# A change to a kernel

A Trainium2 kernel in Tile. Each change is traced through the code before it is run; then its result is given, and at the end why.

## The inputs

From the reference program:

~~~python
D_MODEL = 1024
BATCH = 1
SEQ = 512
DEPTH = 1
D_MIX = D_MODEL
N_GROUPS = 4
GROUP_W = D_MIX // N_GROUPS
A_HEADS = 4
A_QK_DIM = GROUP_W // A_HEADS // 2
A_V_DIM = 2 * A_QK_DIM
B_HEADS = 4
B_HEAD_DIM = GROUP_W // B_HEADS
MOBA_BLOCK = 256
MOBA_TOPK = 3
C_HEADS = 4
C_V_DIM = GROUP_W // C_HEADS
C_K_DIM = C_V_DIM // 2
GLA_RANK = 16
GLA_TAU = 16.0
GLA_CHUNK = 64
D_WIDTH = GROUP_W
D_BLOCKS = 4
D_BLOCK_DIM = D_WIDTH // D_BLOCKS
CONV_W = 4
LRU_C = 8.0
N_EXPERTS = 32
TOP_K = 4
D_FF = D_MODEL
SWIGLU_ALPHA = 1.702
SWIGLU_LIMIT = 7.0
MOE_BLOCK = 128
Q_BLOCK = 128
EPS = 1e-6
A_Q = A_HEADS * 2 * A_QK_DIM
A_K = A_HEADS * 2 * A_QK_DIM
A_V = A_HEADS * A_V_DIM
B_Q = GROUP_W
B_K = GROUP_W
B_V = GROUP_W
C_Q = C_HEADS * C_K_DIM
C_K = C_HEADS * C_K_DIM
C_V = C_HEADS * C_V_DIM
C_G = GLA_RANK
C_R = C_HEADS * C_V_DIM
D_X = D_WIDTH
D_G = D_WIDTH
D_IN = A_Q + A_K + A_V + B_Q + B_K + B_V + C_Q + C_K + C_V + C_G + C_R + D_X + D_G
DEPTH_2 = 2
NSA_HEADS = 8
N_SELECT = 16
def setup_inputs(seed=0):
    out = dict(first_inputs(seed))
    for name, value in second_inputs(seed + 1).items():
        if name != "x":
            out[name + "_2"] = value
    return out
def setup_inputs(seed=0):
    import zlib
    import numpy as np
    out = dict(_drawn_inputs(seed))
    spreads = {}
    factors = {'a_q_gain': 6.613,
     'a_k_gain': 6.739,
     'a_lam_q1': 2.844,
     'a_lam_k1': 4.531,
     'a_lam_q2': 200.0,
     'b_q_gain': 8.0,
     'b_k_gain': 8.0,
     'c_b_g': 6.244,
     'c_out_gain': 6.771,
     'd_b_a': 8.0,
     'd_b_x': 8.0,
     'router_b': 4.732,
     'exp_b_up': 8.0,
     'exp_b_down': 8.0,
     'cmp_pos_k_2': 7.894,
     'mla_q_norm_2': 8.0,
     'mla_kv_norm_2': 3.315,
     'nsa_out_norm_2': 4.198,
     'mla_out_norm_2': 4.234,
     'mlp_norm_2': 2.885}
    for name, (base, spread) in spreads.items():
        noise = np.random.default_rng([zlib.crc32(name.encode()), seed]).standard_normal(out[name].shape)
        drawn = base * np.exp(spread * noise) if base else spread * noise
        out[name] = __import__('jax').numpy.asarray(drawn.astype(out[name].dtype))
    for name, factor in factors.items():
        out[name] = (out[name] * factor).astype(out[name].dtype)
    return out
~~~

## The kernel

This version passes the check below. Parts that the changes do not touch are left out, as marked.

~~~python
from collections import deque
from contextlib import ExitStack
from types import SimpleNamespace
import numpy as np
import concourse.bass as bass
import concourse.tile as tile
from concourse import mybir
from concourse.bass import ds
F32 = mybir.dt.float32
F32R = mybir.dt.float32r
BF = mybir.dt.bfloat16
I32 = mybir.dt.int32
# ... lines 13 to 137 left out
class K:
    def __init__(self, tc, I, out, consts, consts2=None):
        self.tc, self.nc, self.I, self.out = tc, tc.nc, I, out
# ... lines 141 to 146 left out
    def nm(self, s):
        self.uid += 1
        return f"{s}_{self.uid}"
    def pool(self, stack, name, bufs=1, space=None, side=None):
# ... lines 151 to 217 left out
    def mixer(self):
        nc, I = self.nc, self.I
# ... lines 220 to 222 left out
        xp = self.pool(x2st, "xr2", side="right")
# ... lines 224 to 241 left out
        nm = self.nm
# ... lines 243 to 254 left out
        todo, slot = [], [0]
# ... lines 256 to 266 left out
        with self.tc.manual_schedule():
# ... lines 268 to 274 left out
            x = xp.tile([128, NT, D], F32, name="x_in", tag="x")
# ... lines 276 to 635 left out
            gsd = xp.tile([128, 2, D], F32, name="gsd", tag="gs")
            gsx = xp.tile([128, D], F32, name="gsx", tag="gs2")
# ... lines 638 to 685 left out
            scr = xp.tile([128, NT, D], F32, name="scr", tag="x")
# ... lines 687 to 747 left out
            gs = xp.tile([128, 2, D], F32, name="gs", tag="gs")
            gs2 = xp.tile([128, D], F32, name="gs2", tag="gs2")
# ... lines 750 to 960 left out
            x = xp.tile([128, NT, D], F32, name="xr", tag="x")
# ... lines 962 to 966 left out
            R.x1, R.g2b, R.gs2, R.G2, R.SH2, R.gp, R.xp = x, g2b, gs2, G2, SH2, gp, xp
# ... lines 968 to 1024 left out
        nc, I = self.nc, self.I
# ... lines 1026 to 1091 left out
                lambda: V.max(R.mx[:, i], l),
                lambda: V.max_index(R.ix[:, i], R.mx[:, i], l),
                lambda: V.tensor_copy(R.ixf[:, i], R.ix[:, i, 0:4]),
                lambda: V.tensor_tensor(R.oh4[:, i % 2], bc(self.c("iota32")[:, None, :], [128, 4, NE]),
                                        bc(R.ixf[:, i, :, None], [128, 4, NE]), op=ALU.is_equal),
                lambda: V.tensor_reduce(R.msk_b[:, i], R.oh4[:, i % 2].rearrange("p j e -> p e j"), axis=AX.X, op=ALU.max)]
        def pos(i):
            pp = bank("SSMU"[i])
            MM(pp[:, :NE], R.lt_b, R.msk_b[:, i], start=True, stop=i == 0)
            for q in range(i):
                MM(pp[:, :NE], R.ones_b, R.msk_b[:, q], start=False, stop=q == i - 1)
            pt[i] = pp
        def place(i):
            V.scalar_tensor_tensor(R.pos1[:, i, 0:NE], pt[i][:, :NE], 1.0, R.msk_b[:, i], op0=ALU.add, op1=ALU.mult)
        def rst(i):
            return self.rstd_ops(R.rs[:, i:i + 2], R.ssq[:, i:i + 2], D)
        def together(*chains):
            for n in range(max(len(c) for c in chains)):
                for c in chains:
                    if n < len(c):
                        c[n]()
        a(0)
        g(0)
        a(1)
        g(1)
        b(0)
        a(2)
        g(2)
        c(0)
        together(rst(0))
        a(3)
        g(3)
        b(1)
        c(1)
        h2(0)
        h2(1)
        b(2)
        together(rst(2), top(0), top(1))
        lo(0)
        lo(1)
        c(2)
        b(3)
        pos(0)
        pos(1)
        c(3)
        h2(2)
        lo(2)
        place(0)
        place(1)
        h2(3)
        together(top(2), top(3))
        pos(2)
        pos(3)
        lo(3)
        place(2)
        place(3)
        for i in range(NT):
            put(i)
        for i in range(NT):
            keep(i)
    def gates(self, R):
        nc = self.nc
        V, ACT = nc.vector, nc.scalar.activation
        V.tensor_tensor(R.lg, R.lg, bc(R.mx[:, :, 0:1], [128, NT, NE]), op=ALU.subtract)
        ACT(R.gd, R.lg, AF.Exp)
        V.tensor_mul(R.gd, R.gd, R.msk_b)
        V.tensor_reduce(R.gsum, R.gd, axis=AX.X, op=ALU.add)
        V.reciprocal(R.gsum, R.gsum)
        V.tensor_mul(R.gd, R.gd, bc(R.gsum[:, :, None], [128, NT, NE]))
        V.tensor_copy(R.aux[:, :, :, 2], R.gd)
        V.tensor_sub(R.aux[:, :, :, 3], R.gd, R.aux.bitcast(F32)[:, :, :, 2])
    def moe(self, R):
        tc, nc, I = self.tc, self.nc, self.I
        V, G = nc.vector, nc.gpsimd
        st = ExitStack()
        hsc, xacc, g2b, gd, pos1, aux, msk_b = R.hsc, R.xacc, R.g2b, R.gd, R.pos1, R.aux, R.msk_b
        iota, ident = self.c("iota1"), self.ident
        self.wp = self.pool(self.ctx, "wt")
        wu = I["exp_w_up"][0].rearrange("e (p k) f -> e p k f", k=KT)
        wd = I["exp_w_down"][0].rearrange("e (p k) f -> e p k f", k=KT)
# ... lines 1172 to 1177 stand in the diff
            units += [(r, "u", k) for k in range(8)]
            if r >= 1:
                units += [(r - 1, "d", k) for k in range(4)]
            if r == LAST - 1:
                units += [(r, "d", k) for k in range(4)]
# ... lines 1183 to 1189 stand in the diff
        own = self.wp2.tile([128, 2048], F32, name="wr0", tag="wr0")
        xr = self.xrow.rearrange("p i d -> p (i d)")
        ring = [b[:, h * 2048:(h + 1) * 2048] for b in (big[0], big[1], xr) for h in range(2)] + [own]
        ring = [ring[6]] + ring[:6]
        slot, before, last = {}, {}, [-1] * 7
        for u in range(NU):
            n = min(range(7 if u < NU - 8 else 5), key=lambda j: last[j])
            slot[u], before[u], last[n] = ring[n], last[n], u
        done = [0, 0]
        def pump(most=AHEAD):
            while done[0] < min(NU, most) and before[done[0]] < done[1]:
                load(done[0])
                done[0] += 1
        reg = {}
        def fetch(dst, e, t, k, cols):
            if not isinstance(e, int):
                e = ds(e, 1)
            w = lambda v: v if isinstance(e, int) else v.rearrange("a p k f -> (a p) k f")
            if t == "u" and not cols:
                s = w(wu[e, :, k:k + 1])
                d = dst.rearrange("p (k f) -> p k f", k=1)
            elif t == "u":
                c, h = divmod(k, 2)
                for s_ in range(2):
                    nc.sync.dma_start(dst.rearrange("p (k s f) -> p k s f", k=4, s=2)[:, :, s_],
                                      w(wu[e, :, 4 * h:4 * h + 4, s_ * D + c * 256:s_ * D + c * 256 + 256]))
                return
            elif not cols:
                s = w(wd[e, :, 2 * k:2 * k + 2])
                d = dst.rearrange("p (k f) -> p k f", k=2)
            else:
                n, h = divmod(k, 2)
                s = w(wd2[e, :, 4 * h:4 * h + 4, n * 512:(n + 1) * 512])
                d = dst.rearrange("p (k f) -> p k f", k=4)
            nc.sync.dma_start(d, s)
        def load(u):
            e, t, k = units[u]
            if e >= J0 and (t, k) == ("u", 0):
                reg[e] = nc.sync.value_load(ordi[0:1, e:e + 1], min_val=0, max_val=NE - 1)
            raws[u] = slot[u]
            fetch(slot[u], reg.get(e, e), t, k, e in COLS)
        nset = [0]
        def split_of(raw, cut=CUT):
            p, n = (self.wp3, 2) if nset[0] % 3 else (self.wp2, 1)
            nset[0] += 1
            w = p.tile([128, 2, 2 * D], F32R, name=self.nm("ws"), tag="ws", bufs=n)
            wh, wl = w[:, 0], w[:, 1]
            nc.scalar.activation(wh, raw, AF.Copy)
            for E, s in ((G, slice(cut, 2 * D)), (V, slice(0, cut))):
                if s.start < s.stop:
                    E.tensor_sub(wl[:, s], raw[:, s], wh.bitcast(F32)[:, s])
            return wh, wl
        def split(u):
            sp2[u] = split_of(raws.pop(u), CUTD if u >= SPLIT and units[u - SPLIT][1] == "d" else CUT)
            done[1] = u + 1
        b_raw, d_raw = slot[6][:, 0:D], slot[6][:, D:D + 512]
        with tc.manual_schedule():
            pump(6)
            for i in range(4):
                s = slice(32 * i, 32 * i + 32)
                nc.sync.dma_start(b_raw[s], I["exp_b_up"][0][:, i // 2 * D:i // 2 * D + D])
                nc.sync.dma_start(d_raw[s], I["exp_b_down"][0][:, i // 2 * 512:i // 2 * 512 + 512])
            rt = ExitStack()
            hp = self.pool(rt, "rtr")
            self.wp3 = self.wp2
            split(0)
            R.router(hp)
            rt.close()
        R.rst.close()
        R.x2st.close()
        self.wp3 = self.pool(st, "wt3")
        kp = self.pool(st, "moek")
        xp = self.pool(st, "moex")
        ps_u = self.pool(st, "psu", space=PSUM)
        ps_d = self.pool(st, "psd", space=PSUM)
        ps_t = self.pool(st, "pst", space=PSUM)
        h2h, h2l = R.h2h, R.h2l
        mst = ExitStack()
        mp = self.pool(mst, "moew", side="right")
        T = lambda: ps_t.tile([128, 512], F32, name=self.nm("pt"), tag="t", bufs=2)
        idx = kp.tile([128, NE + 1], I32, name="idx")
        gsl = kp.tile([128, NE + 1], F32, name="gsl")
        bup = kp.tile([128, D], F32R, name="bup")
        id2 = kp.tile([128, NE], F32R, name="id2")
        bdn = kp.tile([128, 512], F32R, name="bdn")
        def bias():
            for b, r in ((bup, b_raw), (bdn, d_raw)):
                nc.scalar.activation(b, r, AF.Copy)
                for q in (1, 3):
                    s = slice(32 * q, 32 * q + 32)
                    G.tensor_sub(b[s], r[s], b.bitcast(F32)[s])
            for q in range(4):
                s = slice(32 * q, 32 * q + 32)
                G.tensor_copy(id2[s], ident[s, s])
        sl = {}
        def slots(e, part):
            if part == 0:
                oh = xp.tile([128, NT, 128], F32R, name=self.nm("oh"), tag="oh", bufs=2)
                for i in range(NT):
                    V.tensor_scalar(oh[:, i], iota, pos1[:, i, e:e + 1], None, op0=ALU.is_equal)
                sl[e] = [oh, None]
            if part == 1:
                sl[e][1] = pa = ps_d.tile([128, 512], F32, name=self.nm("pa"), tag="d", bufs=2)
                for i in range(NT):
                    nc.tensor.matmul(pa[:, 0:4], sl[e][0][:, i], aux[:, i, e if e < NE else PX], start=i == 0, stop=i == NT - 1)
            if part == 2:
                self.slot_row(R.gp, sl[e][1], idx[:, e:e + 1])
            if part == 3:
                V.tensor_reduce(gsl[:, e:e + 1], sl[e][1][:, 2:4], axis=AX.X, op=ALU.add)
        def gather(e, part=None):
            if not on_pe(e):
                if part in (None, 2):
                    xg[e] = xp.tile([128, D], F32, name=self.nm("xg"), tag="xg")
                    G.indirect_dma_start(out=xg[e], out_offset=None, in_=hsc[:, :],
                                         in_offset=bass.IndirectOffsetOnAxis(ap=idx[:, e:e + 1], axis=0))
            elif part in (None, 0):
                gather_pe(e, sl[e][0])
        def gather_pe(e, oh, mid=None):
            xg[e] = xp.tile([128, D], F32, name=self.nm("xg"), tag="xg")
            for n in range(2):
                s = lambda v: v.rearrange("p (a n k) -> p n a k", n=2, k=4)[:, n]
                pg = T()
                po = pg.rearrange("p (a k) -> p a k", k=4)
                for i in range(NT):
                    nc.tensor.matmul(po, oh[:, i], s(h2h[:, i]), start=i == 0, stop=False)
                    nc.tensor.matmul(po, oh[:, i], s(h2l[:, i]), start=False, stop=i == NT - 1)
                nc.scalar.activation(xg[e][:, n * 512:(n + 1) * 512], pg, AF.Copy)
                if mid and n == 0:
                    mid()
        def halves(v, k):
            return v.rearrange("p (n a k) -> p n a k", n=2, k=4)[:, k // 4, :, k % 4]
        def xsplit(e):
            xT[e] = self.tsplit(xp, ps_t, xg.pop(e), "v" if e in (1, VX) else "x", *[halves] * on_pe(e))
        def scatter_rows(oh, name):
# ... lines 1324 to 1330 stand in the diff
            s = slice(n * 512, (n + 1) * 512)
            yh = xp.tile([128, 2, 512], F32R, name=self.nm("yh"), tag="v" + "hl"[n])
            nc.scalar.activation(yh[:, 0], y, AF.Copy)
            V.tensor_sub(yh[:, 1], y, yh.bitcast(F32)[:, 0])
            for i in range(NT):
                for q in range(2):
                    nc.tensor.matmul(banks[i], ohT[:, i * 128:(i + 1) * 128], yh[:, q], start=q == 0, stop=q == 1)
                V.tensor_add(self.xrow[:, i, s], banks[i], self.xrow[:, i, s])
        def bias_mm(out, e, b, s, c, stop=True):
            q = slice(64 * s, 64 * s + 64)
            sel = bc(id2[q, e:e + 1], [64, 128]) if isinstance(e, int) else e[q]
            nc.tensor.matmul(out, sel, b[q, c], start=False, stop=stop)
        def mm_up(e, pu, k, w, sel):
            wh, wl = w
            xh, xl = xT[e]
            for n in range(4):
                s = slice(n * 512, (n + 1) * 512)
                self.mm3(pu[n // 2][:, n % 2], (xh[:, k], xl[:, k]), (wh[:, s], wl[:, s]), k == 0, False)
            if k == 7:
                for n in range(4):
                    bias_mm(pu[n // 2][:, n % 2], sel, bup, n // 2, slice(n % 2 * 512, n % 2 * 512 + 512))
        def mm_down(e, pd, k, w, sel):
            wh, wl = [t.rearrange("p (j f) -> p j f", j=2) for t in w]
            ah, al = aT[e]
            for j in range(2):
                kk = k * 2 + j
                for n in range(2):
                    s = slice(n * 512, (n + 1) * 512)
                    self.mm3(pd[n], (ah[:, kk], al[:, kk]), (wh[:, j, s], wl[:, j, s]), kk == 0, False)
            if k == 3:
                for n in range(2):
                    bias_mm(pd[n], sel, bdn, n, slice(0, 512))
        def new_pu(e=""):
            return [ps_u.tile([128, 2, 512], F32, name=self.nm(f"pu{e}"), tag="u", bufs=2) for _ in range(2)]
        def new_pd():
            return [ps_d.tile([128, 512], F32, name=self.nm("pd"), tag="d", bufs=2) for _ in range(2)]
        def mm(u):
            e, t, k = units[u]
            w = sp2.pop(u)
            if t == "u" and e not in COLS:
                if k == 0:
                    pus[e] = new_pu(e)
                mm_up(e, pus[e], k, w, e)
            elif t == "u":
                c, h = divmod(k, 2)
                if h == 0:
                    pus[e] = ps_u.tile([128, 2, 2, 256], F32, name=self.nm(f"pu{e}"), tag="u", bufs=2)
                wh, wl = [v.rearrange("p (k s f) -> p k s f", k=4, s=2) for v in w]
                for n, b in enumerate(COLS[e]):
                    pu = pus[e][:, :, n]
                    xh, xl = xT[b]
                    for k4 in range(4):
                        kk = 4 * h + k4
                        for s in range(2):
                            self.mm3(pu[:, s], (xh[:, kk], xl[:, kk]), (wh[:, k4, s], wl[:, k4, s]), kk == 0 and n == 0, False)
                    if h:
                        for s in range(2):
                            bias_mm(pu[:, s], e, bup, s, slice(c * 256, (c + 1) * 256), b == COLS[e][-1])
                if h and c < 3:
                    ev["late"] = lambda: swiglu_cols(e, c)
                elif h:
                    swiglu_cols(e, c)
            elif e not in COLS:
                if k == 0:
                    pds[e] = new_pd()
                mm_down(e, pds[e], k, w, e)
            else:
                n, h = divmod(k, 2)
                wh, wl = [v.rearrange("p (k f) -> p k f", k=4) for v in w]
                for b in COLS[e]:
                    if h == 0:
                        pds[b] = ps_d.tile([128, 512], F32, name=self.nm("pd"), tag="d", bufs=2)
                    ah, al = aT[b]
                    for k4 in range(4):
                        kk = 4 * h + k4
                        self.mm3(pds[b], (ah[:, kk], al[:, kk]), (wh[:, k4], wl[:, k4]), kk == 0, False)
                    if h:
                        bias_mm(pds[b], e, bdn, n, slice(0, 512))
        def swiglu_cols(e, c):
            if c == 0:
                for b, tag in zip(COLS[e], ("ll", "gg")):
                    act[b] = mp.tile([128, D], F32, name=self.nm("ll"), tag=tag)
                ev["t"] = mp.tile([128, 4, 256], F32, name=self.nm("sgc"), tag="sg")
# ... lines 1414 to 1426 left out
        def swiglu(e, part):
            if part == 0:
                pu = pus.pop(e)
                gg = mp.tile([128, D], F32, name=self.nm("gg"), tag="gg")
                ll = mp.tile([128, D], F32, name=self.nm("ll"), tag="ll")
                sg = mp.tile([128, D], F32, name=self.nm("sg"), tag="sg")
# ... lines 1433 to 1443 left out
        def asplit(e):
            aT[e] = self.tsplit(xp if e == VX else mp, ps_t, act.pop(e), "v" if e == VX else "a",
                                *[lambda v, k: v[:, k * 128:(k + 1) * 128]] * (e in COLS or e == VX))
        def asplit_cols(e, ks):
            if e not in aT:
                aT[e] = [mp.tile([128, KT, 128], F32R, name=self.nm("a"), tag="a" + q) for q in "hl"]
# ... lines 1450 to 1457 left out
        def fin_half(e, n):
            if n == 0:
                p, tag = (xp, "xg") if e == VX else (mp, "ye")
                ye[e] = p.tile([128, D], F32, name=self.nm("ye"), tag=tag)
            s = slice(n * 512, (n + 1) * 512)
            pd = pds[e] if e in COLS or e == VX else pds[e][n]
# ... lines 1464 to 1542 left out
        with tc.manual_schedule():
# ... lines 1544 to 1548 left out
            for u, (e, t, k) in enumerate(units):
# ... lines 1550 to 1568 left out
                if t == "u":
                    if k == 0 and 2 <= e < LAST:
                        fin(e - 2)
                        if e - 2 == PX:
                            fin(VX)
                    if k == 0 and e == LAST:
                        fin(e - 1)
                    if k == 4 and e == LAST:
                        for i in range(NT):
                            nc.sync.dma_start(self.xrow[:, i], xacc[i * 128:(i + 1) * 128, :])
                    if k == (1 if e in COLS else 2) and 1 <= e < LAST:
                        asplit(e - 1)
                        if e - 1 == PX:
                            asplit(VX)
                    if (e, k) == (PX - 1, 1):
                        xsplit(VX)
                        gather(PX, 2)
                    if e == PX - 2 and k == 0:
                        slots(VX, 0)
                    if e == PX - 2 and k == 7:
                        for i in range(1, 4):
                            slots(VX, i)
                    if e + 2 < NE and k in (3, 5, 6):
                        slots(e + 2, {3: 0, 5: 1, 6: 2}[k])
                        if k == 6:
                            slots(e + 2, 3)
                            if e + 2 == LAST:
                                ev["ohT"] = scatter_rows(sl[LAST][0], "ohT")
                else:
                    if e < LAST - 1 and k < 3 and e + 1 not in COLS:
                        swiglu(e + 1, k)
                    if (e, k) == (LAST - 1, 0):
# ... lines 1601 to 1609 left out
                    if (e + 3, k) == (PX, 3):
                        gather(VX, 0)
                if (e, t, k) == (LAST, "u", 6):
                    asplit_cols(e, range(0, 4))
                if (e, t) == (LAST, "d") and k < 2:
                    asplit_cols(e, range(4 + 2 * k, 6 + 2 * k))
                mm(u)
                if t == "d" and e in COLS and e != LAST and k % 2:
                    for b in COLS[e]:
                        fin_half(b, k // 2)
                if (e, t) == (LAST, "d") and k % 2:
                    if k == 1:
                        ev["y"] = mp.tile([128, D], F32, name="yl", tag="ye")
                    n = k // 2
                    own_rows(ev["y"], pds[LAST], gsl[:, LAST:LAST + 1], n)
                    ev[n] = ev["y"][:, n * 512:(n + 1) * 512]
                if (e, t, k) == (LAST, "d", 2):
                    combine(ev["ohT"], ev[0], 0, [v[:, i] for v in new_pu() for i in range(2)])
# ... lines 1628 to 1631 left out
            combine(ev["ohT"], ev[1], 1, [T(), T()] + new_pd())
        nv = nc.values_load(nx[0:1, 0:1], min_val=0, max_val=NX)
        with tc.For_i(0, nv, 1):
            oh = xp.tile([128, NT, 128], F32R, name="ohx", tag="oh", bufs=2)
            gx = gsl[:, VX:VX + 1]
            selx, ei = self.extra_rows(mp, ps_t, oh, gx, SimpleNamespace(xs1=xs1, xst=xst, xen=xen, cnt=cnt, gd=gd))
            s = nc.sync.value_load(ei[0:1, 0:1], min_val=0, max_val=NE - 1)
            gather_pe("x", oh)
            xT["x"] = self.tsplit(xp, ps_t, xg.pop("x"), "x", halves)
            pus["x"] = new_pu()
            for t, k in [("u", k) for k in range(8)] + [("d", k) for k in range(4)]:
# ... lines 1643 to 1647 left out
                if k == 0:
                    for i in range(3):
                        swiglu("x", i)
                    aT["x"] = self.tsplit(mp, ps_t, act.pop("x"), "a")
                    pds["x"] = new_pd()
                mm_down("x", pds["x"], k, w, selx)
            ohT = scatter_rows(oh, "ohT")
            y = mp.tile([128, D], F32, name="yx", tag="ye")
            pu = [v[:, i] for v in new_pu() for i in range(2)]
            for n in range(2):
                own_rows(y, pds["x"][n], gx, n)
                combine(ohT, y[:, n * 512:(n + 1) * 512], n, pu)
# ... lines 1660 to 1665 left out
    def extra_rows(self, pool, ps, oh, gx, Q):
# ... lines 1667 to 1688 left out
        for i in range(NT):
            V.tensor_scalar(oh[:, i], self.c("iota1"), v[:, i, 0:1], None, op0=ALU.is_equal)
        pa = ps.tile([128, 512], F32, name=self.nm("pxa"), tag="t", bufs=2)
        for i in range(NT):
            nc.tensor.matmul(pa[:, 0:2], oh[:, i], ax[:, i], start=i == 0, stop=i == NT - 1)
# ... lines 1694 to 1855 left out
        nc, I, ps = self.nc, self.I, self.ps
# ... lines 1857 to 1875 left out
        todo, slot = [], [0]
# ... lines 1877 to 2319 left out
        nc, I = self.nc, self.I
# ... lines 2321 to 2352 left out
        nc, I = self.nc, self.I
# ... lines 2354 to 2395 left out
    def tsplit(self, mp, ps, src, tag, cols=lambda v, k: v[:, k::KT]):
        nc = self.nc
        h = mp.tile([128, KT, 128], F32R, name=self.nm(tag + "h"), tag=tag + "h", bufs=1)
        l = mp.tile([128, KT, 128], F32R, name=self.nm(tag + "l"), tag=tag + "l", bufs=1)
# ... lines 2400 to 2416 left out
    I = {n: nc.dram_tensor("in_" + n, a.shape, mybir.dt.from_np(a.dtype), kind="ExternalInput").ap()
         for n, a in arrays.items()}
# ... lines 2419 to 2426 left out
~~~

## The check

Each version is built for the chip and then run in the instruction-level simulator with its race detector on. The run must end, and the outputs must be finite and agree with the reference within bounds. A version can fail by a data race, a semaphore race, a deadlock, NaN or inf, wrong values, a read of memory that it has not written, or a refusal by the build. The simulator fills memory that was never written with NaN and refuses most reads of bytes that still belong to an earlier tile. Tile gives a tile its slot at its first write; tiles of one tag take their slots in the order in which the code first writes them, while other ready work may be reordered; a deadlock over slots is found when the kernel is built.

## Change 1, to the kernel above

~~~diff
--- before.py
+++ after.py
@@ -1172,6 +1172,7 @@
         wd2 = I["exp_w_down"][0].rearrange("e (k p) f -> e p k f", k=KT)
         PX, J0, LAST, VX = 16, 6, NE - 1, NE
         COLS = {0: (0,), PX: (PX, VX), LAST: (LAST,)}
+        DMA = [e for e in range(4, LAST) if e % 2 == 0 or e in (15, 17, 21)]
         xg, xT, aT, act, pus, pds, raws, sp2, ye = {}, {}, {}, {}, {}, {}, {}, {}, {}
         units = []
         for r in range(NE):
@@ -1183,7 +1184,7 @@
         units = [u for n, u in enumerate(units) if u not in units[:n]] + [(LAST, "d", k) for k in range(4)]
         NU = len(units)
         AHEAD, SPLIT, CUT, CUTD, XS, GA, XA = 9, 2, 1536, 1152, 1, 4, 5
-        on_pe = lambda e: e < 4 or e in (VX, LAST) or e % 2 == 1 and e not in (15, 17, 21)
+        on_pe = lambda e: e not in DMA
         self.xrow = self.wp.tile([128, NT, D], F32, name="xrow", tag="X")
         big = [self.wp.tile([128, 4096], F32, name=self.nm("wr"), tag="wr", bufs=2) for _ in range(2)]
         self.wp2 = self.pool(st, "wt2")
@@ -1324,7 +1325,7 @@
             pt = T()
             for i in range(NT):
                 nc.tensor.transpose(pt[:, i * 128:(i + 1) * 128], oh.bitcast(F32)[:, i], ident)
-            t = xp.tile([128, 512], F32R, name=self.nm(name), tag="oh", bufs=2)
+            t = mp.tile([128, 512], F32R, name=self.nm(name), tag="ohT")
             nc.scalar.activation(t, pt, AF.Copy)
             return t
         def combine(ohT, y, n, banks):
~~~

### Trace

1. The hunks in order.
 - Hunk 1 adds a Python list `DMA`, built from `range(4, LAST)`; it names no buffer.
 - Hunk 2 rewrites `on_pe` as `e not in DMA`; it steers `gather` and `xsplit`, hence `xg`, `xT`, the `ps_t` banks and the indirect DMA.
 - Hunk 3 moves the `scatter_rows` tile, `[128, 512]` F32R, from `xp` tag `"oh"` (two slots) to `mp` tag `"ohT"` (the pool's default count).

2. Hunk 1, values. N_EXPERTS is 32, and the pairing of `idx` width `NE + 1` with `VX = NE` gives LAST = 31, VX = 32. `range(4, 31)` yields 4 to 30. Kept are 4, 6, ..., 30 and 15, 17, 21. The line stands after `LAST` is assigned, so nothing is read unbound. The printed part of `moe` has no other use of the name `DMA`.

3. Hunk 2: is any expert moved to the other path?
 - e = 0 to 3: old true by `e < 4`; new true, below the range.
 - e = 4: old false (even); new false.
 - e = 5: old true; new true.
 - e = 15, 17, 21: old false; new false.
 - e = 16 (PX): false in both.
 - e = 30: false in both.
 - e = 31: old true by `LAST`; new true, since the range stops at 30.
 - e = 32: old true by `VX`; new true, out of range.
 The truth table is identical, so the layouts written by `gather_pe` still meet `halves` in `xsplit`. The loop's `"x"` calls `gather_pe` and `tsplit` directly and never reaches `on_pe`.

4. Hunk 3, existence of the pool. `mp = self.pool(mst, "moew", side="right")` is opened before `scatter_rows` is defined. The first call comes at `e + 2 == LAST` with k = 6, so e = 29. `mp` is still used by `mp.tile(... name="yx", tag="ye")` inside `For_i`, so it is open for both calls. The variable is a closure name, valid when called.

5. Slot order for the main phase. Does the sole `"ohT"` slot block anything? The first tile is written by `nc.scalar.activation(t, pt, AF.Copy)` at e = 29, and read by `combine(ev["ohT"], ev[0], 0, ...)` and `combine(ev["ohT"], ev[1], 1, ...)` at the end of LAST. No other printed tile uses that tag, and no second one is requested between them. No wait cycle forms.

6. Slot order inside the loop. Each pass makes one `"oh"` tile, `ohx`, then one `"ohT"` tile. The `ohT` write follows the last main-phase `combine`, which is the previous owner's last reader. Within a pass, both n = 0 and n = 1 read `ohT` before the next pass writes it. Tile's dependency on the released slot, and the loop's back edge, order that rewrite.

7. The abandoned `"oh"` slot. In the old code the third tile after slots(30) and slots(31) took the slot of expert 30. Now `ohx` comes next and takes it. Expert 30's one-hot is read by its `pa` matmuls and expert 31's also by `gather_pe` and the transposes, all issued before the loop. Only waits on past readers are involved.

8. Operands. The new tile has the same shape, dtype and 128 partitions, and still begins at partition 0. ScalarE reads PSUM `pt` and writes SBUF; the PE reads `ohT[:, i * 128:(i + 1) * 128]` as stationary operand. All 512 columns are written by one activation before any read. PSUM use is unchanged.

9. Space. The new tag costs 512 × 4 = 2048 bytes per partition, while `"oh"` stays at two slots of 2048. Visible parts in KiB: `xrow` 16, `wr` 32, `wr0` 8, `ws` 16 + 32, `kp` about 6.4, `xp` 4 + 4 + 8 + 8 = 24, `mp` (`ll`, `gg`, `sg`, `ye`, `ah`, `al`) 24. That makes about 158. `h2h` and `h2l` add perhaps 32 if F32R. The Trainium skill's SBUF page gives about 208 usable. Constants, `g2b`, `gp` and the tiles of left-out lines are not printed, so the total cannot be formed; the printed part leaves room for 2 KiB.

10. Weighing. The rewritten predicate is equal on every expert, and the moved tile has a live pool, a private slot and a full write before reading. The riskiest new access is the loop's rewrite of the one-slot `ohT`, closed by `combine` being the last reader in each pass. The residual risk is a build refusal for space, which no printed sum shows. The forecast is that it passes.

Verdict before the run: it passes the check (chance of passing: 77 in 100).

### Result

The version passed the check.

## Why change 1 passed

A near version deadlocked:

~~~text
DeadlockException: Deadlock detected!
Tile ohT_1422_12779 (needed by I-12780, InstActivation from kernel.py::1329) is waiting for a slot of tag 'oh' of pool 'moex' (bufs=2); all of that tag's slots are held by oh_1381_12404, oh_1415_12709.
Tile pt_1430_12836 (needed by I-12837, InstMatmult from kernel.py::1315) is waiting for a slot of tag 't' of pool 'pst' (bufs=2); all of that tag's slots are held by pt_1421_12774, pt_1429_12826.
If the tiles on a line above must be live at the same time, raise bufs= for their tag or give some of them another tag.
  line 2421, in kernel: with tile.TileContext(nc) as tc:
~~~

From that version to this one:

~~~diff
--- before.py
+++ after.py
@@ -1173,5 +1173,5 @@
         PX, J0, LAST, VX = 16, 6, NE - 1, NE
         COLS = {0: (0,), PX: (PX, VX), LAST: (LAST,)}
-        DMA = [e for e in range(4, LAST) if e % 4 == 0 or e in (15, 17, 18, 21)]
+        DMA = [e for e in range(4, LAST) if e % 2 == 0 or e in (15, 17, 21)]
         xg, xT, aT, act, pus, pds, raws, sp2, ye = {}, {}, {}, {}, {}, {}, {}, {}, {}
         units = []
@@ -1326,5 +1326,5 @@
             for i in range(NT):
                 nc.tensor.transpose(pt[:, i * 128:(i + 1) * 128], oh.bitcast(F32)[:, i], ident)
-            t = xp.tile([128, 512], F32R, name=self.nm(name), tag="oh", bufs=2)
+            t = mp.tile([128, 512], F32R, name=self.nm(name), tag="ohT")
             nc.scalar.activation(t, pt, AF.Copy)
             return t
~~~

The weakest place is `scatter_rows(sl[LAST][0], "ohT")`, called at e = 29, k = 6, while the one-hots of experts 30 and 31 fill the two `"oh"` slots.

In the near version 30 is not in `DMA` (30 % 4 is 2), so `gather_pe(30, ...)` still has to read its one-hot. The message fits this, likely with oh_1381 as expert 30's tile and oh_1415 as expert 31's. The ScalarE copy into `ohT` waits for an `"oh"` slot. Its source pt_1421 therefore stays held, and pt_1429, likely the first half of `gather_pe`, holds the other `"t"` slot. The matmul into pt_1430, likely the second half, cannot start; it is the read that would free expert 30's one-hot. The cycle closes.

Here `tag="ohT"` in `mp` gives the copy its own slot, so pt_1421 can drain. Also `e % 2 == 0` puts 30 back on the indirect DMA, so its one-hot ends with the `pa` matmuls. The kernel before change 1 had only that second protection. By step 3's truth table, that kernel is the near version with the `DMA` hunk alone, and it passes the check; the `scatter_rows` hunk alone is not run from the near version. The rule, a tile waits while its tag's slots are held, comes from the message.

On a chip. No chip run of this version is shown, and a pass in the simulator leaves that open.

The trace in hindsight. The forecast was right. Step 5, with step 3's truth table and step 7's list of expert 30's readers, decided it. The recount gives about 158 KiB for step 9's parts, expert 30 among the 17 entries of `DMA`, and 2048 bytes for the new tag. Step 9's "perhaps 32" for `h2h` and `h2l` rests on left-out lines; the pass settles that the space suffices. Steps 3 and 7 had the two facts together, that 30 stays off the PE gather and that its one-hot ends at `pa`, but did not say that the old shared tag depended on them. No second fault was named.

To carry over. When experts move between gather paths or a tile changes its tag, list which later reads keep each slot of that tag, and check that the next tile's first write does not precede those reads while holding a PSUM slot they need.
